# A change to a kernel

A Trainium2 kernel in raw Bass for eight cores. Each change is traced through the code before it is run; then its result is given, and at the end why.

## The inputs

From the reference program:

~~~python
D_MODEL = 1024
BATCH = 8
SEQ = 2048
DEPTH = 1
DEC_BATCH = 16
DEC_SEQ = 16
PAST_LEN = 4096
CHUNK = 64
WINDOW = 128
WIN_CHUNKS = WINDOW // CHUNK
N_HEADS = 16
N_KV_HEADS = 4
HEAD_DIM = 64
GROUP_REP = N_HEADS // N_KV_HEADS
ATTN_WIDTH = N_HEADS * HEAD_DIM
KV_WIDTH = N_KV_HEADS * HEAD_DIM
POOL_WINDOWS = (2, 4, 8, 16)
N_POOL_GROUPS = len(POOL_WINDOWS)
POOL_WIDTH = D_MODEL
POOL_GROUP = POOL_WIDTH // N_POOL_GROUPS
POOL_HIST = max(POOL_WINDOWS) - 1
N_BUCKETS = 32
MAX_DISTANCE = 128
EPS = 1e-6
NEG_INF = -1e30
SPLIT_SIZES = (ATTN_WIDTH, KV_WIDTH, KV_WIDTH, ATTN_WIDTH, POOL_WIDTH, POOL_WIDTH, D_MODEL, D_MODEL)
IN_WIDTH = sum(SPLIT_SIZES)
def setup_inputs(seed: int = 0) -> dict:
    key = jax.random.key(seed)
    ks = jax.random.split(key, 16)
    def nrm(k, shape, scale):
        return jax.random.normal(k, shape, jnp.float32) * scale
    return {
        "x_prompt": nrm(ks[0], (BATCH, SEQ, D_MODEL), 1.0),
        "x_sample": nrm(ks[1], (DEC_BATCH, DEC_SEQ, D_MODEL), 1.0),
        "state_attn_k": nrm(ks[2], (DEPTH, DEC_BATCH, WINDOW, N_KV_HEADS, HEAD_DIM), 1.0),
        "state_attn_v": nrm(ks[3], (DEPTH, DEC_BATCH, WINDOW, N_KV_HEADS, HEAD_DIM), 1.0),
        "state_pool": nrm(ks[4], (DEPTH, DEC_BATCH, POOL_HIST, POOL_WIDTH), 1.0),
        "norm_gain": 1.0 + nrm(ks[5], (DEPTH, D_MODEL), 0.1),
        "w_in": nrm(ks[6], (DEPTH, D_MODEL, IN_WIDTH), D_MODEL ** -0.5),
        "q_norm_gain": 1.0 + nrm(ks[7], (DEPTH, HEAD_DIM), 0.1),
        "k_norm_gain": 1.0 + nrm(ks[8], (DEPTH, HEAD_DIM), 0.1),
        "attn_sinks": nrm(ks[9], (DEPTH, N_HEADS), 1.0),
        "rel_bias": nrm(ks[10], (N_BUCKETS, N_HEADS), 0.5),
        "pool_w": nrm(ks[11], (DEPTH, N_POOL_GROUPS, POOL_GROUP, POOL_GROUP), POOL_GROUP ** -0.5),
        "pool_scale": 1.0 + nrm(ks[12], (DEPTH, POOL_WIDTH), 0.1),
        "w_attn_br": nrm(ks[13], (DEPTH, ATTN_WIDTH, D_MODEL), ATTN_WIDTH ** -0.5),
        "w_pool_br": nrm(ks[14], (DEPTH, POOL_WIDTH, D_MODEL), POOL_WIDTH ** -0.5),
        "w_out": nrm(ks[15], (DEPTH, D_MODEL, D_MODEL), D_MODEL ** -0.5),
    }
~~~

## The kernel

This version passes the check below. Parts that the changes do not touch are left out, as marked.

~~~python
from contextlib import ExitStack
import math
import numpy as np
import concourse.bass as bass
import concourse.mybir as mybir
from concourse.bass_utils import run_bass_kernel_spmd
F32 = mybir.dt.float32
BF16 = mybir.dt.bfloat16
ALU = mybir.AluOpType
AF = mybir.ActivationFunctionType
NCORES = 8
SEQ = 2048
D = 1024
NT = SEQ // 128
NTOK = SEQ + 32
NCH = 5
CH = NTOK // NCH
EPS = 1e-6
RING = 8
GORDER = (3, 2, 1, 0)
NG_GATES = 3
EARLY = 2
FINS_EARLY = 5
EARLY_TILES = (EARLY * CH + 127) // 128
TILES = [[t for t in range(NT + 1) if c * CH < min(t * 128 + 128, NTOK) <= c * CH + CH] for c in range(NCH)]
STORED = [(typ, i) for typ, n in (("k", 2), ("v", 2), ("q", 8), ("ag", 8), ("pu", 8), ("pg", 8), ("ma", 8), ("mp", 8),
                                  ("wa", 8), ("wp", 8), ("wo", 8), ("pw", 2)) for i in range(n)]
NBLK = len(STORED)
SQUARES = ((1, 0, 0, 1), (1, 1, 0, 2), (2, 0, 1, 1), (2, 1, 1, 2), (3, 0, 1, 7), (3, 1, 1, 8), (4, 0, 2, 4), (4, 1, 2, 5))
SUMS = {(0, 3): 1, (0, 4): 2, (1, 3): 1, (1, 4): 2, (1, 9): 1, (2, 0): 2, (2, 6): 1, (2, 7): 2}
MEANS = ((0, 5), (1, 5), (2, 1), (3, 0))
NORMS = {(c, n): range(2 * (n - 6), 2 * (n - 5)) for c in range(2) for n in range(6, 10)}
NORMS.update({(c, n): range(n - 4 + c, n - 3 + c) for c in range(2, 4) for n in range(4 - c, 12 - c)})
STATIC = (("k", 0, 0), ("k", 1, 0), ("v", 0, 0), ("v", 1, 0))
def cols(c):
    return slice(c * CH, (c + 1) * CH)
def tile_cols(t):
    return slice(t * 128, min((t + 1) * 128, NTOK))
class Banks:
    def __init__(self):
        self.n = [0] * 8
        self.i = 0
    def rot(self, lo, n):
        self.i += 1
        return self.use(lo + self.i % n)
    def use(self, b):
        self.n[b] += 1
        return (b, self.n[b])
def plan():
    bk = Banks()
    out = []
    def step(kind, *a, banks=(), blocks=()):
        out.append((kind, a, list(banks), list(blocks)))
    waiting = []
    def unit(typ, i, c):
        step("qa", typ, i, c, banks=[bk.rot(0, 5)], blocks=[(typ, i, 0)])
        waiting.append((typ, i, c))
    def values(t):
        for sq in range(1 if t < NT else 2):
            step("v", t, sq, banks=[bk.use(7)], blocks=[("v", 0, 0), ("v", 1, 0)])
    def mean(c):
        step("ms", c, banks=[bk.use(7)])
    def norms(c, ks):
        for k in ks:
            step("ht", c, k)
    for p in range(4):
        step("sq", 0, p)
    mean(0)
    norms(0, range(8))
    for c in range(NCH):
        for n, (typ, i) in enumerate([("k", 0), ("k", 1)] + [("q", i) for i in range(8)]):
            unit(typ, i, c)
            for cs, p, cw, nw in SQUARES:
                if (cw, nw) == (c, n):
                    step("sq", cs, p)
            if 0 <= n - 4 < len(TILES[c]):
                values(TILES[c][n - 4])
            if (c, n) in SUMS:
                step("tree", c + 1 if (c, n) not in ((1, 9), (2, 6), (2, 7)) else c + 2, SUMS[c, n])
            if (c, n) in MEANS:
                mean(c + 1)
            if (c, n) in NORMS:
                norms(c + 1, NORMS[c, n])
            if len(waiting) == 3:
                step("qb", waiting.pop(0), waiting.pop(0))
        if c == 2:
            step("setup", banks=[bk.use(7)])
    step("toeplitz")
    step("qb", waiting.pop(0), waiting.pop(0))
    def gate(typ, i, c):
        step("gate", typ, i, c, banks=[bk.rot(0, 8)], blocks=[(typ, i, 0)])
    for i in range(8):
        for c in range(NCH):
            gate("pg", i, c)
    def pool_parts(lo, n):
        its = [(lo + k, GORDER[(lo + k) // NCH], (lo + k) % NCH) for k in range(n)]
        for k in range(n + 2):
            if k < n:
                for j in range(2):
                    yield "pu", its[k] + (j,)
            if 0 < k <= n:
                yield "mix", its[k - 1]
            if k < n:
                yield "pre", its[k]
            if k > 1:
                yield "pool", its[k - 2]
    def pool_step(kind, a, banks):
        if kind == "pu":
            it, g, c, j = a
            step("pu", it, g, j, c, banks=[banks()], blocks=[("pu", 2 * g + j, 0)])
        elif kind == "pool":
            step("pool", *a, banks=[banks(), banks()])
        else:
            step(kind, *a)
        return kind in ("pu", "pool")
    gates = [("ag", i, c) for i in range(8) for c in range(NCH)]
    n_pool = NG_GATES * NCH * 3
    n_taken = 0
    for kind, a in pool_parts(0, NG_GATES * NCH):
        if pool_step(kind, a, lambda: bk.rot(0, 8)):
            n_taken += 1
            while gates and (40 - len(gates)) * n_pool < n_taken * 40:
                gate(*gates.pop(0))
    for g in gates:
        gate(*g)
    step("bias")
    items = [(t, 0, kb) for t in range(NT) for kb in range(2)]
    for n in range(4):
        items.insert(2 * EARLY_TILES + 2 + 5 * n, (NT, n // 2, n % 2))
    n_first = 2 * EARLY_TILES
    def dense_bank():
        return bk.rot(4, 4)
    fins = [(c, jb) for jb in range(8) for c in range(EARLY)]
    def early_parts():
        for jb in range(8):
            for c in range(EARLY):
# ... lines 137 to 149 left out
    def early_step(kind, a):
        if kind == "gm1":
            step("gm1", *a, banks=[dense_bank()], blocks=[(("ma", "mp")[a[2]], a[0], 0)])
        elif kind == "br1":
            step("br1", *a, banks=[dense_bank()], blocks=[(("wa", "wp")[a[2]], a[0], 0)])
        elif kind == "fin":
            step("fin", *a, banks=[dense_bank()], blocks=[("wo", a[1], 0)])
        else:
            step(kind, *a)
        return kind != "th"
    first = list(pool_parts(NG_GATES * NCH, (4 - NG_GATES) * NCH))
# ... lines 161 to 163 left out
    def fill(upto, parts, do):
        while parts and (taken[0] < upto or parts[0][0] == "th"):
            taken[0] += do(*parts.pop(0))
    pair = [(0, bk.n[0]), (1, bk.n[1])]
    def scores(item, kt):
        t = item[0]
        if t == 0 and kt == 0:
            return
        step("sc", *item, kt, banks=pair)
    def fill_at(x):
        if x <= 2 * n_first:
            fill(n_one * x / (2 * n_first), first, lambda k, a: pool_step(k, a, dense_bank))
        else:
            fill(n_one + (n_two - 4) * (x - 2 * n_first) / (2 * (len(items) - n_first)), later, early_step)
    scores(items[0], 0)
    scores(items[0], 1)
    for n, item in enumerate(items):
        if n == n_first:
            fill(n_one + 1, first, lambda k, a: pool_step(k, a, dense_bank))
            step("early")
            taken[0] = n_one
        if n + 1 < len(items):
            scores(items[n + 1], 0)
        fill_at(2 * n + 1)
        if n + 1 < len(items):
            scores(items[n + 1], 1)
        od = [bk.use(2), bk.use(3)]
        step("pv", *item, banks=od)
        step("norm", *item, banks=od)
        fill_at(2 * n + 2)
    fill(n_one + n_two + 1, later, early_step)
    step("residual")
    def merge(jb, c):
        step("gm", jb, c, banks=[bk.rot(0, 8), bk.rot(0, 8)], blocks=[("ma", jb, 1), ("mp", jb, 1)])
        step("br", jb, c, banks=[bk.rot(0, 8), bk.rot(0, 8)], blocks=[("wa", jb, 1), ("wp", jb, 1)])
    def final(c):
        for jb in range(8):
            step("fin", c, jb, banks=[bk.rot(0, 8)], blocks=[("wo", jb, 1)])
    fins = fins[FINS_EARLY:]
    for jb in range(8):
        for c in range(EARLY, NCH):
            merge(jb, c)
            if fins:
                a = fins.pop(0)
                step("fin", *a, banks=[bk.rot(0, 8)], blocks=[("wo", a[1], 0)])
    for c in range(EARLY, NCH):
        final(c)
    return out
def build_program():
    nc = bass.Bass("TRN2", target_bir_lowering=False, dynamic_dma_scratch_size=2048)
    def din(name, shape):
        return nc.dram_tensor(name, shape, F32, kind="ExternalInput").ap()
    def dout(name, shape):
        return nc.dram_tensor(name, shape, F32, kind="ExternalOutput").ap()
# ... lines 218 to 235 left out
    scr = nc.dram_tensor("scr", [16, 128 * 384], F32, kind="Internal").ap()
    steps = plan()
    with ExitStack() as es:
        def sb(name, shape, dt):
            return es.enter_context(nc.sbuf_tensor(name, shape, dt))
        def sem(name):
            return es.enter_context(nc.semaphore(name))
# ... lines 243 to 247 left out
        pw_sb = sb("pw_sb", [128, 2, 1024], BF16)
        bd_bf = sb("bd_bf", [128, 128], BF16)
        ones_bf = sb("ones_bf", [128, 64], BF16)
        pars = sb("pars", [128, 37], F32)
# ... lines 252 to 257 left out
        AT = 2080 + 2304 + 2048 + 256 + 256 + 256 + 2048 + 1024 + 1024
        PL = 832 + 3 * 928 + 2 * 928
        arena = sb("arena", [128, AT + PL], F32)
        off = [0]
        def carve(n_f32):
            o = off[0]
            off[0] += n_f32
            return arena[:, o:o + n_f32]
        kT = carve(2080).bitcast(BF16).rearrange("p (b n) -> p b n", b=2)
        vv = carve(2304).bitcast(BF16).rearrange("p (t c) -> p t c", t=18)
        E = carve(2048).bitcast(BF16).rearrange("p (a h q) -> p a h q", a=2, h=16)
        kTst = carve(256).bitcast(BF16).rearrange("p (s b k) -> p s b k", s=2, b=2)
        vst = carve(256).bitcast(BF16).rearrange("p (s c) -> p s c", s=2)
        hist = carve(256).rearrange("p (b s x) -> p b s x", b=8, s=2)
        pt = carve(2048).bitcast(BF16).rearrange("p (i f c) -> p i f c", i=4, f=2)
        praw = carve(1024).bitcast(BF16).rearrange("p (i f c) -> p i f c", i=2, f=2)
        dsb = carve(1024).rearrange("p (i c) -> p i c", i=2)
        mixed = carve(832).bitcast(BF16).rearrange("p (i j c) -> p i j c", i=2, j=2)
        U = carve(2784).rearrange("p (i j c) -> p i j c", i=3, j=2)
        A_, B_ = (carve(928).rearrange("p (j c) -> p j c", j=2) for _ in range(2))
        est = arena[:, AT - 4096:AT].rearrange("p (i c) -> p i c", i=4)
        th1 = arena[:, AT:AT + 1664].bitcast(BF16).rearrange("p (i w c) -> p i w c", i=2, w=4)
        tt = arena[:, AT + 1664:AT + 3328].rearrange("p (i w c) -> p i w c", i=2, w=2)
        z1 = arena[:, AT + 3328:AT + 4992].rearrange("p (w c) -> p w c", w=4)
        pwf = pw_sb[:, :, :].rearrange("p a c -> p (a c)").bitcast(F32)
        xr1 = [arena[:, AT + 4992:AT + 4992 + CH], pwf[:, 0:CH], pwf[:, CH:2 * CH], xrx[:, 0, :], xrx[:, 1, :]]
        xr = arena[:, 0:6 * 4 * CH].rearrange("p (i j c) -> p i j c", i=6, j=4)
        mo = 6 * 4 * CH
        th = arena[:, mo:mo + 2 * CH].bitcast(BF16).rearrange("p (i w c) -> p i w c", i=2, w=2)
        gpf = gp[:, :, :].rearrange("p b n -> p (b n)").bitcast(F32)
        gaf = ga[:, :, :].rearrange("p b n -> p (b n)").bitcast(F32)
        xbuf = [gpf[:, 8 * CH * i:8 * CH * (i + 1)].rearrange("p (k c) -> p k c", k=8) for i in range(2)]
        xbuf.append(arena[:, AT:AT + 8 * CH].rearrange("p (k c) -> p k c", k=8))
        fixed = arena[:, AT + 8 * CH:AT + 8 * CH + 2048].bitcast(BF16).rearrange("p (i c) -> p i c", i=4)
        rst = gpf[:, 16 * CH:20 * CH].rearrange("p (i w c) -> p i w c", i=2, w=2)
        sqf = gaf[:, 0:3328].rearrange("p (k c) -> p k c", k=8)
        sqr = gaf[:, 3328:4160].bitcast(BF16).rearrange("p (i c) -> p i c", i=4)
        rsx = gaf[:, 4160:4992].rearrange("p (i c) -> p i c", i=2)
        kf = gaf[:, 4992:5312].rearrange("p (b c) -> p b c", b=2)
        vo = gaf[:, 5312:6080].rearrange("p (i c) -> p i c", i=3)
        S_sb = gaf[0:16, 6080:6464]
        G_sb = gaf[0:32, 6464:6848]
        tb = gaf[0:32, 6848:6864]
        ones_f = gaf[:, 6864:6992]
        esink = gaf[:, 6992:7072].rearrange("p (i c) -> p i c", i=5)
        eparts = gaf[:, 7072:7088].bitcast(BF16).rearrange("p (i c) -> p i c", i=2)
        psum = es.enter_context(nc.psum_tensor("psum", [128, 8 * 512], F32))
        pb = [psum[:, i * 512:(i + 1) * 512] for i in range(8)]
        pb01 = psum[:, 0:1024].rearrange("p (f c) -> p f c", f=2)
        pb56 = psum[:, 5 * 512:7 * 512].rearrange("p (f c) -> p f c", f=2)
        filled = [sem("filled%d" % i) for i in range(8)]
        emptied = [sem("emptied%d" % i) for i in range(8)]
        w_in = [sem("w_in%d" % i) for i in range(RING)]
        x0_in = [sem("x0_in%d" % i) for i in range(4)]
        x_in = [sem("x_in%d" % i) for i in range(6)]
        fixed_in = [sem("fixed_in%d" % i) for i in range(4)]
        xr_in = [sem("xr_in%d" % i) for i in range(6)]
        y_sent = sem("y_sent")
        xr1_in = [sem("xr1_in%d" % i) for i in range(5)]
        y1_sent = [sem("y1_sent%d" % i) for i in range(5)]
        pw_in = sem("pw_in")
        add1 = sem("add1")
        tail_in = sem("tail_in")
        par_in = sem("par_in")
        rb_in = sem("rb_in")
        inv_in = sem("inv_in")
        cm_in = sem("cm_in")
        ones_done = sem("ones_done")
        esink_done = sem("esink_done")
        xsq_done = sem("xsq_done")
        tree = sem("tree")
        rx_done = sem("rx_done")
        h_done = sem("h_done")
        mean_full = sem("mean_full")
        mean_gone = sem("mean_gone")
        sq_done = sem("sq_done")
        rs_done = sem("rs_done")
        kf_done = sem("kf_done")
        vo_done = sem("vo_done")
        kv_sent = sem("kv_sent")
        s_sent = sem("s_sent")
        toe = sem("toe")
        e_exp = sem("e_exp")
        e_done = sem("e_done")
        st_in = sem("st_in")
        hist_sem = sem("hist_sem")
        o_state = sem("o_state")
        sc_full = sem("sc_full")
        sc_gone = sem("sc_gone")
        pt_full = sem("pt_full")
        th_done = sem("th_done")
        ln_done = sem("ln_done")
        parts = sem("parts")
        rd_done = sem("rd_done")
        o_done = sem("o_done")
        ain = sem("ain")
        halo = sem("halo")
        sums = sem("sums")
        pu_mix = sem("pu_mix")
# ... lines 357 to 361 left out
        for kind, a, banks, blocks in steps:
            at[(kind,) + a] = banks
        def full(key, i=-1):
            b, u = at[key][i]
            return filled[b], u
        def gone(key, i=-1):
            b, u = at[key][i]
            return emptied[b], u
        order, final_step = [], {}
        for si, (kind, a, banks, blocks) in enumerate(steps):
# ... lines 372 to 378 left out
        loads_at = {}
        for i in range(RING, len(order)):
            loads_at.setdefault(final_step[order[i - RING]] + 1, []).append(i)
        units = [u for kind, a, banks, blocks in steps if kind == "qb" for u in a]
# ... lines 383 to 387 left out
        for kind, a, banks, blocks in steps:
# ... lines 389 to 392 left out
        for kind, a, banks, blocks in steps:
            if kind == "sc":
                n_score[a] = len(owner)
                owner.append(a[0:3])
        def ring_block(blk):
            if blk in STATIC:
                return fixed[:, STATIC.index(blk), :].rearrange("p (k c) -> p k c", k=8)
            return ring[:, number[blk] % RING, :].rearrange("p (k c) -> p k c", k=8)
        def item_shape(t, sq):
            return (t * 128, 128) if t < NT else (SEQ + 16 * sq, 16)
        def key_tile(t, sq, kb, kt, hf):
            h = slice(hf * 64, (hf + 1) * 64)
            g = slice((2 * kb + hf) * 64, (2 * kb + hf + 1) * 64)
            if t < NT:
                s = t - 1 + kt
                return kT[h, kb, s * 128:(s + 1) * 128], vv[:, s, g], 128
            if kt == 0:
                return kTst[h, sq, kb, :], vst[:, sq, g], 128
            return kT[h, kb, SEQ + 16 * sq:SEQ + 16 * sq + 16], vv[0:16, NT + sq, g], 16
        def x_load(e, c):
            for p in range(2):
                e.dma_start(out=xbuf[c % 3][:, 4 * p:4 * p + 4, :].rearrange("p k c -> p (k c)"), in_=xT[2 * c + p]).then_inc(x_in[2 * (c % 3) + p], 16)
        def residual(e, n):
            c, jb = early_fins[n]
            e.dma_start(out=xr1[n % 5], in_=xT[2 * c + jb // 4, :, (jb % 4) * CH:(jb % 4 + 1) * CH]).then_inc(xr1_in[n % 5], 16)
        @block.sync
        def _(e):
# ... lines 420 to 428 left out
            for kind, a, banks, blocks in steps:
# ... lines 430 to 434 left out
                elif kind == "toeplitz":
                    e.wait_ge(*gone(("setup",)))
                    e.dma_start(out=scr.rearrange("h (r i) -> h r i", i=384), in_=S_sb.unsqueeze(1).to_broadcast([16, 128, 384])).then_inc(s_sent, 16)
                    e.dma_start(out=hist, in_=hist_in).then_inc(hist_sem, 16)
# ... lines 439 to 459 left out
                elif kind == "residual":
                    e.wait_ge(*full(("pv",) + items[-1]))
                    e.wait_ge(ain, len(items))
                elif kind == "br":
                    jb, c = a
# ... lines 465 to 467 left out
                elif kind == "fin":
# ... lines 469 to 472 left out
                    if c < EARLY:
                        n = early_fins.index(a)
                        e.dma_start(out=dst, in_=xr1[n % 5]).then_inc(y1_sent[n % 5], 16)
                        if n and n + 4 < len(early_fins):
                            e.wait_ge(y1_sent[(n - 1) % 5], 16 * ((n - 1) // 5 + 1))
                            residual(e, n + 4)
                    else:
                        e.dma_start(out=dst, in_=xr[:, i - 4, jb % 4, :]).then_inc(y_sent, 16)
            for i in range(5):
                e.wait_ge(y1_sent[i], 16 * len(early_fins[i::5]))
            e.wait_ge(y_sent, 16 * 24)
            e.wait_ge(kv_sent, 16 * 4)
# ... lines 485 to 487 left out
        def _(e):
            def load(i):
                typ, j, _ = order[i]
                e.dma_start(out=ring[:, i % RING, :], in_=wts[STORED.index((typ, j))]).then_inc(w_in[i % RING], 16)
            e.dma_start(out=bd_bf[:, :], in_=cM).then_inc(cm_in, 16)
            e.memset(ones_f, 1.0 / D).then_inc(ones_done, 1)
            e.memset(ones_bf[:, :], 1.0).then_inc(ones_done, 1)
            def load_fixed(i):
                typ, j, _ = STATIC[i]
                e.dma_start(out=fixed[:, i, :], in_=wts[STORED.index((typ, j))]).then_inc(fixed_in[i], 16)
# ... lines 498 to 512 left out
            for si, (kind, a, banks, blocks) in enumerate(steps):
# ... lines 514 to 517 left out
                if kind == "toeplitz":
                    e.wait_ge(*full(("v", NT, 1)))
                    e.wait_ge(*full(("qa",) + units[-1]))
                    e.wait_ge(h_done, 8 * NCH)
                    e.memset(U[:, 0, :, 0:16], 0.0).then_inc(halo, 1)
                elif kind == "pre":
                    it, g, c = a
                    w, b0 = 2 << g, 2 * g
                    L = 432 if c < NCH - 1 else 464
# ... lines 527 to 537 left out
                    if it < 19:
                        if it >= 2:
                            e.wait_ge(pu_mix, it - 1)
                        if c < NCH - 1:
                            e.tensor_copy(out=U[:, (it + 1) % 3, :, 0:16], in_=Ui[:, :, 416:432]).then_inc(halo, 1)
                        else:
                            e.memset(U[:, (it + 1) % 3, :, 0:16], 0.0).then_inc(halo, 1)
                    e.wait_ge(add1, it + 1)
# ... lines 546 to 556 left out
                    if c == 0:
                        F = A if g in (0, 2) else B
# ... lines 559 to 564 left out
                    e.tensor_tensor(out=mT[:, jb, cols(c)], in0=tt[:, n_m % 2, 0, :], in1=tt[:, n_m % 2, 1, :], op=ALU.add).then_inc(mTd, 1)
                    n_m += 1
                elif kind == "br":
                    jb, c = a
                    e.wait_ge(*gone(("br", jb, c)))
                    e.tensor_tensor(out=mT[:, jb, cols(c)], in0=tt[:, n_m % 2, 0, :], in1=tt[:, n_m % 2, 1, :], op=ALU.add).then_inc(mTd, 1)
                    n_m += 1
        @block.scalar
        def _(e):
            n_q = n_n = n_m = 0
            for kind, a, banks, blocks in steps:
                if kind == "sq":
                    c, p = a
                    if c == 0:
                        ks = slice(2 * p, 2 * p + 2)
                        e.wait_ge(x0_in[p], 16)
                    else:
                        ks = slice(4 * p, 4 * p + 4)
                        e.wait_ge(*full(("ms", c - 1)))
                        e.wait_ge(x_in[2 * (c % 3) + p], 16 * (2 if c == 4 else 1))
                    e.activation(out=sqf[:, ks, :], in_=xbuf[c % 3][:, ks, :], func=AF.Square).then_inc(xsq_done, 1)
                elif kind == "ms":
                    c, = a
                    b, u = banks[0]
                    e.wait_ge(filled[b], u)
                    if c >= 2:
                        e.wait_ge(h_done, 8 * (c - 1))
                    e.activation(out=rsx[:, c % 2, :], in_=pb[b][:, 0:CH], func=AF.Ln, bias=EPS).then_inc(emptied[b], 1)
                    e.wait_ge(emptied[b], u)
                    e.activation(out=rsx[:, c % 2, :], in_=rsx[:, c % 2, :], func=AF.Exp, scale=-0.5).then_inc(rx_done, 1)
                elif kind == "setup":
                    b, u = banks[0]
                    e.wait_ge(filled[b], u)
                    e.activation(out=S_sb, in_=pb[b][0:16, 0:384], func=AF.Copy).then_inc(emptied[b], 1)
                    e.wait_ge(par_in, 16)
                    e.activation(out=esink[:, 0, :], in_=sink_t, func=AF.Exp).then_inc(esink_done, 1)
                elif kind == "qa":
                    b, u = banks[0]
                    n_q += 1
                    e.wait_ge(filled[b], u)
                    if n_q > 4:
                        e.wait_ge(mean_full, (n_q - 5) // 2 + 1)
                    e.activation(out=sqr[:, n_q % 4, :], in_=pb[b][:, 0:CH], func=AF.Square).then_inc(sq_done, 1)
                elif kind == "qb":
                    n = units.index(a[0]) // 2 + 1
                    e.wait_ge(mean_full, n)
                    if n > 2:
                        e.wait_ge(*gone(("qa",) + units[2 * n - 6]))
                        e.wait_ge(*gone(("qa",) + units[2 * n - 5]))
                    e.activation(out=rst[:, n % 2, :, :], in_=pb56[:, :, 0:CH], func=AF.Ln, bias=EPS).then_inc(mean_gone, 1)
                    e.wait_ge(mean_gone, n)
                    e.activation(out=rst[:, n % 2, :, :], in_=rst[:, n % 2, :, :], func=AF.Exp, scale=-0.5).then_inc(rs_done, 1)
                elif kind == "gate":
                    typ, i, c = a
                    b, u = banks[0]
                    e.wait_ge(filled[b], u)
                    if i == 0 and c == 0:
                        e.wait_ge(h_done, 8 * NCH)
                        e.wait_ge(*gone(("qa",) + units[-1]))
                        e.wait_ge(kv_sent, 16 * 4)
                        e.wait_ge(s_sent, 16)
                        e.wait_ge(parts, 7)
                    dst = (ga if typ == "ag" else gp)[:, i, cols(c)]
                    e.activation(out=dst, in_=pb[b][:, 0:CH], func=AF.Silu).then_inc(emptied[b], 1)
                elif kind == "bias":
                    for i, (ab, hh) in enumerate(((0, 0), (0, 1), (1, 0), (1, 1))):
                        e.wait_ge(toe, 16 * 4)
                        e.activation(out=E[:, ab, hh * 8:(hh + 1) * 8, :].rearrange("p h q -> p (h q)"), in_=est[:, i, :], func=AF.Exp).then_inc(e_exp, 1)
                elif kind == "sc":
                    t, sq, kb, kt = a
                    q0, nq = item_shape(t, sq)
                    n = n_score[a]
                    nk = key_tile(t, sq, kb, kt, 0)[2]
                    e.wait_ge(sc_full, n)
                    if n > 2:
                        e.wait_ge(pt_full, n - 2)
                    elif n == 1:
                        e.wait_ge(e_exp, 4)
                    e.activation(out=praw[0:nk, n % 2, :, 0:4 * nq], in_=pb01[0:nk, :, 0:4 * nq], func=AF.Exp, scale=0.125).then_inc(sc_gone, 1)
                elif kind == "norm":
                    t, sq, kb = a
                    q0, nq = item_shape(t, sq)
                    b, u = banks[1]
                    n_n += 1
                    e.wait_ge(filled[b], u)
                    if n_n > 2:
                        e.wait_ge(ain, n_n - 2)
                    ds = dsb[:, n_n % 2, 0:4 * nq]
                    e.activation(out=ds, in_=pb[b][:, 0:4 * nq], func=AF.Ln).then_inc(emptied[b], 1)
                    e.wait_ge(emptied[b], u)
                    e.activation(out=ds, in_=ds, func=AF.Exp, scale=-1.0).then_inc(rd_done, 1)
                elif kind == "pu":
                    it, g, j, c = a
                    b, u = banks[0]
                    e.wait_ge(filled[b], u)
                    if it >= 3:
                        e.wait_ge(pu_mix, it - 2)
                        e.wait_ge(halo, it - 1)
                        e.wait_ge(po_done, 2 * ((it - 3 + 1) // NCH))
                    Uj = U[:, it % 3, j, :]
                    if c < NCH - 1:
                        e.activation(out=Uj[:, 16:16 + CH], in_=pb[b][:, 0:CH], func=AF.Copy).then_inc(emptied[b], 1)
                    else:
                        e.activation(out=Uj[:, 16:400], in_=pb[b][:, 0:384], func=AF.Copy)
                        e.activation(out=Uj[:, 400:464].rearrange("p (s x) -> p s x", s=2)[:, :, 16:32], in_=pb[b][:, 384:416].rearrange("p (s x) -> p s x", s=2), func=AF.Copy).then_inc(emptied[b], 1)
                elif kind == "th":
                    jb, = a
                    e.wait_ge(*gone(("gm1", jb, EARLY - 1, 1)))
                    e.activation(out=z1, in_=z1, func=AF.Ln, bias=1.0).then_inc(ln_done, 1)
                    if jb >= 2:
                        e.wait_ge(*gone(("br1", jb - 2, EARLY - 1, 1)))
                    e.wait_ge(ln_done, jb + 1)
                    e.activation(out=th1[:, jb % 2, :, :], in_=z1, func=AF.Exp, scale=-1.0).then_inc(th_done, 1)
                elif kind == "gm1":
                    jb, c, w = a
# ... lines 680 to 687 left out
                    e.wait_ge(filled[b], u)
                    e.activation(out=z1[:, 2 * c + w, :], in_=pb[b][:, 0:CH], func=AF.Exp, scale=-1.0).then_inc(emptied[b], 1)
                elif kind == "gm":
                    jb, c = a
                    if n_m == 0:
                        e.wait_ge(ain, len(items))
                    for w in range(2):
                        b, u = banks[w]
                        e.wait_ge(filled[b], u)
                        if n_m >= 2:
                            e.wait_ge(*gone(("br",) + merges[2 * 8 + n_m - 2], w))
                        e.activation(out=th[:, n_m % 2, w, :], in_=pb[b][:, 0:CH], func=AF.Tanh, scale=0.5).then_inc(emptied[b], 1)
                    n_m += 1
        @block.vector
        def _(e):
            n_n = n_m = n_vo = 0
            for kind, a, banks, blocks in steps:
# ... lines 705 to 710 left out
                elif kind == "tree":
                    c, p = a
                    n = 4 * (c - 1)
                    if p == 1:
                        e.wait_ge(xsq_done, 4 + 2 * (c - 1) + 1)
                        e.tensor_tensor(out=sqf[:, 0:2, :], in0=sqf[:, 0:2, :], in1=sqf[:, 2:4, :], op=ALU.add).then_inc(tree, 1)
                    else:
                        e.wait_ge(xsq_done, 4 + 2 * (c - 1) + 2)
                        e.tensor_tensor(out=sqf[:, 4:6, :], in0=sqf[:, 4:6, :], in1=sqf[:, 6:8, :], op=ALU.add).then_inc(tree, 1)
# ... lines 720 to 723 left out
                elif kind == "v":
                    t, sq = a
                    n = 128 if t < NT else 16
                    b, u = banks[0]
                    e.wait_ge(filled[b], u)
                    if t >= NT - 1:
                        e.tensor_copy(out=vo[0:n, n_vo, :], in_=pb[b][0:n, 0:256]).then_inc(vo_done, 1)
                        n_vo += 1
                    e.tensor_copy(out=vv[0:n, t + sq, :], in_=pb[b][0:n, 0:256]).then_inc(emptied[b], 1)
                elif kind == "qb":
                    n = units.index(a[0]) // 2 + 1
                    e.wait_ge(rs_done, n)
                    for w, (typ, i, c) in enumerate(a):
                        b, u = at["qa", typ, i, c][0]
                        gcol = kgcol if typ == "k" else qgcol
                        if typ == "k" and c == NCH - 1:
                            e.scalar_tensor_tensor(out=kf[:, i, :], in0=pb[b][:, 256:CH], scalar=gcol, in1=rst[:, n % 2, w, 256:CH], op0=ALU.mult, op1=ALU.mult).then_inc(kf_done, 1)
                        dst = kT[:, i, cols(c)] if typ == "k" else qm[:, i, cols(c)]
                        e.scalar_tensor_tensor(out=dst, in0=pb[b][:, 0:CH], scalar=gcol, in1=rst[:, n % 2, w, :], op0=ALU.mult, op1=ALU.mult).then_inc(emptied[b], 1)
                elif kind == "setup":
                    e.wait_ge(par_in, 16)
                    e.wait_ge(esink_done, 1)
# ... lines 746 to 757 left out
                    e.scalar_tensor_tensor(out=esr[:, :, :, :].rearrange("p b f r -> p (b f r)"), in0=esink[:, 2, :], scalar=emask[:, 2:3], in1=esink[:, 4, :], op0=ALU.mult, op1=ALU.add).then_inc(parts, 1)
                elif kind == "bias":
                    e.wait_ge(e_exp, 4)
                    e.memset(E[0:64, 0, :, 64:128], 0.0).then_inc(e_done, 1)
# ... lines 762 to 787 left out
                elif kind == "pre":
                    it, g, c = a
                    L = 432 if c < NCH - 1 else 464
# ... lines 791 to 799 left out
                elif kind == "mix":
                    it, g, c = a
                    w = 2 << g
                    F = A_ if g in (0, 2) else B_
                    e.wait_ge(add1, it + 1)
                    e.wait_ge(sums, sums_at[a])
                    if it >= 2:
                        e.wait_ge(*full(("pool", it - 2, GORDER[(it - 2) // NCH], (it - 2) % NCH)))
                    n = CH if c < NCH - 1 else 384
                    ins = e.scalar_tensor_tensor(out=mixed[:, it % 2, :, 0:n], in0=F[:, :, 16:16 + n], scalar=1.0 / w, in1=U[:, it % 3, :, 16:16 + n], op0=ALU.mult, op1=ALU.subtract)
                    if c == NCH - 1:
                        for j in range(2):
                            ins = e.scalar_tensor_tensor(out=mixed[:, it % 2, j, 384:416].rearrange("p (s x) -> p s x", s=2),
                                                         in0=F[:, j, 400:464].rearrange("p (s x) -> p s x", s=2)[:, :, 16:32], scalar=1.0 / w,
                                                         in1=U[:, it % 3, j, 400:464].rearrange("p (s x) -> p s x", s=2)[:, :, 16:32], op0=ALU.mult, op1=ALU.subtract)
                    ins.then_inc(pu_mix, 1)
                elif kind == "pool":
                    it, g, c = a
# ... lines 818 to 842 left out
                elif kind == "fin":
# ... lines 844 to 846 left out
                    if c < EARLY:
                        n = early_fins.index(a)
                        e.wait_ge(xr1_in[n % 5], 16 * (n // 5 + 1))
                        xs_ = xr1[n % 5]
                    else:
                        i = 2 * (c - EARLY) + jb // 4
                        e.wait_ge(xr_in[i], 16)
                        xs_ = xr[:, i, jb % 4, :]
                    e.scalar_tensor_tensor(out=xs_, in0=pb[b][:, 0:CH], scalar=1.0 if c < EARLY else 0.5, in1=xs_, op0=ALU.mult, op1=ALU.add).then_inc(emptied[b], 1)
        @block.tensor
        def _(e):
            ready = set()
            def weights(blocks):
                for blk in blocks:
                    if blk in STATIC:
                        e.wait_ge(fixed_in[STATIC.index(blk)], 16)
                    elif blk not in ready:
                        ready.add(blk)
                        e.wait_ge(w_in[number[blk] % RING], 16 * (number[blk] // RING + 1))
            def project(bank, blk, src, c, first=False):
                wb = ring_block(blk)
                b, u = bank
                if u > 1:
                    e.wait_ge(emptied[b], u - 1)
                for kc in range(8):
                    if first:
                        e.wait_ge(h_done, 8 * c + kc + 1)
                    ins = e.matmul(pb[b][:, 0:CH], lhsT=wb[:, kc, :], rhs=src[:, kc, cols(c)], start=(kc == 0), stop=(kc == 7))
                ins.then_inc(filled[b], 1)
            for kind, a, banks, blocks in steps:
                if kind == "ms":
                    c, = a
                    b, u = banks[0]
                    if u > 1:
                        e.wait_ge(emptied[b], u - 1)
                    if c == 0:
                        e.wait_ge(ones_done, 2)
                        for k in range(8):
                            e.wait_ge(xsq_done, k // 2 + 1)
                            ins = e.matmul(pb[b][:, 0:CH], lhsT=ones_f, rhs=sqf[:, k, :], start=(k == 0), stop=(k == 7))
                    else:
                        e.wait_ge(tree, 4 * c)
                        ins = e.matmul(pb[b][:, 0:CH], lhsT=ones_f, rhs=sqf[:, 0, :], start=True, stop=True)
                    ins.then_inc(filled[b], 1)
                elif kind == "setup":
                    b, u = banks[0]
                    e.wait_ge(rb_in, 32)
                    if u > 1:
                        e.wait_ge(emptied[b], u - 1)
                    e.matmul(pb[b][0:16, 0:384], lhsT=tb, rhs=G_sb, start=True, stop=True).then_inc(filled[b], 1)
                elif kind == "qa":
                    typ, i, c = a
                    weights(blocks)
                    project(banks[0], blocks[0], hT, c, typ == "k" and i == 0)
                elif kind == "qb":
                    n = units.index(a[0]) // 2 + 1
                    if n == 1:
                        e.wait_ge(cm_in, 16)
                    else:
                        e.wait_ge(mean_gone, n - 1)
                    e.wait_ge(sq_done, 2 * n)
                    for w in range(2):
                        ins = e.matmul(pb[5 + w][:, 0:CH], lhsT=bd_bf[:, :], rhs=sqr[:, (2 * n - 1 + w) % 4, :], start=True, stop=True)
                    ins.then_inc(mean_full, 1)
                elif kind == "v":
                    t, sq = a
                    n = 128 if t < NT else 16
                    t0 = t * 128 + 16 * sq
                    b, u = banks[0]
                    weights(blocks)
                    if u > 1:
                        e.wait_ge(emptied[b], u - 1)
                    for kc in range(8):
                        wv = fixed[:, 2 + kc // 4, (kc % 4) * 256:(kc % 4 + 1) * 256]
                        ins = e.matmul(pb[b][0:n, 0:256], lhsT=hT[:, kc, t0:t0 + n], rhs=wv, start=(kc == 0), stop=(kc == 7))
                    ins.then_inc(filled[b], 1)
                elif kind == "gate":
                    typ, i, c = a
                    weights(blocks)
                    if typ == "pg" and i == 0 and c == 0:
                        e.wait_ge(mean_gone, len(units) // 2)
                    project(banks[0], blocks[0], hT, c)
                elif kind == "sc":
                    t, sq, kb, kt = a
                    q0, nq = item_shape(t, sq)
                    if t == 0 and kb == 0:
                        e.wait_ge(*gone(("qa",) + units[-1]))
                        e.wait_ge(*gone(("v", NT, 1)))
                    if t == NT:
                        e.wait_ge(st_in, 32)
                    n = n_score[a]
                    if n == 1:
                        for b, u in banks:
                            e.wait_ge(emptied[b], u)
                    else:
                        e.wait_ge(sc_gone, n - 1)
                    for hf in range(2):
                        kk, v_, nk = key_tile(t, sq, kb, kt, hf)
                        ins = e.matmul(pb[hf][0:nk, 0:4 * nq].rearrange("p (r q) -> p r q", r=4), lhsT=kk,
                                       rhs=qm[hf * 64:(hf + 1) * 64, kb * 4:(kb + 1) * 4, q0:q0 + nq], start=True, stop=True)
                    ins.then_inc(sc_full, 1)
                elif kind == "pv":
                    t, sq, kb = a
                    q0, nq = item_shape(t, sq)
                    W = 4 * nq
                    (bo, uo), (bd, ud) = banks
                    if uo > 1:
                        e.wait_ge(emptied[bo], uo - 1)
                    if ud > 1:
                        e.wait_ge(emptied[bd], ud - 1)
                    if a == items[0]:
                        e.wait_ge(parts, 7)
                    for hf in range(2):
                        e.matmul(pb[bd][hf * 64:(hf + 1) * 64, 0:W].rearrange("p (r q) -> p r q", r=4), lhsT=ones_bf[:, :],
                                 rhs=esr[:, kb, hf, :].unsqueeze(2).to_broadcast([128, 4, nq]), start=True, stop=False)
                    kts = [kt for kt in range(2) if a + (kt,) in n_score]
                    for kt in kts:
# ... lines 964 to 967 left out
                        for hf in range(2):
                            kk, v_, nk = key_tile(t, sq, kb, kt, hf)
                            ins = e.matmul(pb[bo][hf * 64:(hf + 1) * 64, 0:W], lhsT=v_, rhs=pt[0:nk, n % 4, hf, 0:W], start=first, stop=last)
                        if last:
                            ins.then_inc(filled[bo], 1)
                        for hf in range(2):
                            ins = e.matmul(pb[bd][hf * 64:(hf + 1) * 64, 0:W], lhsT=ones_bf[0:nk, :], rhs=pt[0:nk, n % 4, hf, 0:W], start=False, stop=last)
                        if last:
                            ins.then_inc(filled[bd], 1)
                elif kind == "pu":
                    it, g, j, c = a
                    weights(blocks)
                    project(banks[0], blocks[0], hT, c)
                elif kind == "pool":
# ... lines 982 to 986 left out
                    for ob in range(2):
# ... lines 988 to 990 left out
                        for kc in range(2):
                            ins = e.matmul(pb[b][:, 0:CH], lhsT=wb[:, g % 2, kc, ob * 128:(ob + 1) * 128], rhs=mixed[:, it % 2, kc, :], start=(kc == 0), stop=(kc == 1))
                        ins.then_inc(filled[b], 1)
                elif kind == "gm1":
                    jb, c, w = a
# ... lines 996 to 1009 left out
                elif kind == "br":
                    jb, c = a
                    weights(blocks)
                    if jb == 0 and c == EARLY:
                        e.wait_ge(ain, len(items))
                    project(banks[0], blocks[0], ga, c)
                    project(banks[1], blocks[1], gp, c)
# ... lines 1017 to 1023 left out
def _bucket_onehot():
# ... lines 1025 to 1034 left out
    G = np.zeros((32, 384), np.float32)
    G[bucket, np.arange(384)] = 1.0
    return G
_CACHE = {}
C_Q, C_K, C_V, C_AG, C_PU, C_PG, C_MA, C_MP = 0, 1024, 1280, 1536, 2560, 3584, 4608, 5632
def _heads(j):
    kb, r = divmod(j, 4)
    return np.concatenate([np.arange(64) + 256 * (2 * kb + hf) + 64 * r for hf in range(2)])
def _lay_weights(win, wa, wp, wo, pw):
    def cut(w, cs):
        return w[:, cs].reshape(8, 128, 128).transpose(1, 0, 2).reshape(128, 1024)
# ... lines 1046 to 1048 left out
    for i, (typ, j) in enumerate(STORED):
        nat = np.arange(128) + 128 * j
        if typ in start:
# ... lines 1052 to 1062 left out
        elif typ == "wp":
            out[i] = cut(wp, nat)
        else:
            out[i] = cut(wo, nat)
    return out
def kernel(x_prompt, x_sample, state_attn_k, state_attn_v, state_pool, norm_gain, w_in,
# ... lines 1069 to 1083 left out
    par[:, 0] = np.tile(f(q_norm_gain)[0], 2)
    par[:, 1] = np.tile(f(k_norm_gain)[0], 2)
# ... lines 1086 to 1128 left out
~~~

## The check

Each version is built for the chip and then run in the instruction-level simulator with its race detector on. The run must end, and the outputs must be finite and agree with the reference within bounds. A version can fail by a data race, a semaphore race, a deadlock, NaN or inf, wrong values, a read of memory that it has not written, or a refusal by the build. The simulator fills memory that was never written with NaN and refuses most reads of bytes that still belong to an earlier tile.

## Change 1, to the kernel above

~~~diff
--- before.py
+++ after.py
@@ -53,13 +53,13 @@
         out.append((kind, a, list(banks), list(blocks)))
     waiting = []
     def unit(typ, i, c):
-        step("qa", typ, i, c, banks=[bk.rot(0, 5)], blocks=[(typ, i, 0)])
+        step("qa", typ, i, c, banks=[bk.rot(0, 6)], blocks=[(typ, i, 0)])
         waiting.append((typ, i, c))
     def values(t):
         for sq in range(1 if t < NT else 2):
-            step("v", t, sq, banks=[bk.use(7)], blocks=[("v", 0, 0), ("v", 1, 0)])
+            step("v", t, sq, banks=[bk.rot(0, 6)], blocks=[("v", 0, 0), ("v", 1, 0)])
     def mean(c):
-        step("ms", c, banks=[bk.use(7)])
+        step("ms", c, banks=[bk.rot(0, 6)])
     def norms(c, ks):
         for k in ks:
             step("ht", c, k)
@@ -84,7 +84,7 @@
             if len(waiting) == 3:
                 step("qb", waiting.pop(0), waiting.pop(0))
         if c == 2:
-            step("setup", banks=[bk.use(7)])
+            step("setup", banks=[bk.rot(0, 6)])
     step("toeplitz")
     step("qb", waiting.pop(0), waiting.pop(0))
     def gate(typ, i, c):
@@ -304,7 +304,7 @@
         psum = es.enter_context(nc.psum_tensor("psum", [128, 8 * 512], F32))
         pb = [psum[:, i * 512:(i + 1) * 512] for i in range(8)]
         pb01 = psum[:, 0:1024].rearrange("p (f c) -> p f c", f=2)
-        pb56 = psum[:, 5 * 512:7 * 512].rearrange("p (f c) -> p f c", f=2)
+        pb67 = psum[:, 6 * 512:8 * 512].rearrange("p (f c) -> p f c", f=2)
         filled = [sem("filled%d" % i) for i in range(8)]
         emptied = [sem("emptied%d" % i) for i in range(8)]
         w_in = [sem("w_in%d" % i) for i in range(RING)]
@@ -611,7 +611,7 @@
                     if n > 2:
                         e.wait_ge(*gone(("qa",) + units[2 * n - 6]))
                         e.wait_ge(*gone(("qa",) + units[2 * n - 5]))
-                    e.activation(out=rst[:, n % 2, :, :], in_=pb56[:, :, 0:CH], func=AF.Ln, bias=EPS).then_inc(mean_gone, 1)
+                    e.activation(out=rst[:, n % 2, :, :], in_=pb67[:, :, 0:CH], func=AF.Ln, bias=EPS).then_inc(mean_gone, 1)
                     e.wait_ge(mean_gone, n)
                     e.activation(out=rst[:, n % 2, :, :], in_=rst[:, n % 2, :, :], func=AF.Exp, scale=-0.5).then_inc(rs_done, 1)
                 elif kind == "gate":
@@ -906,7 +906,7 @@
                         e.wait_ge(mean_gone, n - 1)
                     e.wait_ge(sq_done, 2 * n)
                     for w in range(2):
-                        ins = e.matmul(pb[5 + w][:, 0:CH], lhsT=bd_bf[:, :], rhs=sqr[:, (2 * n - 1 + w) % 4, :], start=True, stop=True)
+                        ins = e.matmul(pb[6 + w][:, 0:CH], lhsT=bd_bf[:, :], rhs=sqr[:, (2 * n - 1 + w) % 4, :], start=True, stop=True)
                     ins.then_inc(mean_full, 1)
                 elif kind == "v":
                     t, sq = a
~~~

### Trace

1. Hunks in order.
 - `unit`: `qa` banks go from `rot(0, 5)` to `rot(0, 6)`.
 - `values`: `v` goes from `use(7)` to `rot(0, 6)`.
 - `mean`: `ms` goes from `use(7)` to `rot(0, 6)`.
 - After c == 2: `setup` goes from `use(7)` to `rot(0, 6)`.
 - The view `pb56` becomes `pb67`, over banks 6 and 7.
 - ScalarE's `qb` reads `pb67`.
 - TensorE's `qb` writes `pb[6 + w]`.
 - Semaphores touched through the (bank, use) pairs: `filled[0..7]` and `emptied[0..7]`.

2. The view. `psum[:, 6 * 512:8 * 512]` is 1024 fp32 columns, exactly banks 6 and 7, the end of PSUM. The matmuls write `pb[6][:, 0:416]` and `pb[7][:, 0:416]`, and the Ln reads the same columns through `pb67[:, :, 0:CH]`. Each matmul fills 416 × 4 = 1664 bytes, inside one 2 KiB bank. The printed `qb` read was the only printed user of `pb56`, and it is renamed. Shapes and names agree.

3. Do banks 6 and 7 collide with another user during the projection phase? `qa`, `v`, `ms` and `setup` now all lie in 0 to 5. The first `gate` steps use `rot(0, 8)` and may take 6 or 7 with u = 1, which skips the `emptied` wait. The line `e.wait_ge(mean_gone, len(units) // 2)` at the first `pg` gate on TensorE comes before all of them, and `mean_gone` is incremented by the Ln that reads the pair. That line closes it.

4. Between successive `qb` steps on banks 6 and 7, TensorE waits `mean_gone` to n − 1 before it overwrites, and ScalarE waits `mean_full` to n before it reads. The order holds in both directions.

5. Does a shared `emptied[b]`, incremented by ScalarE (`ms`, `setup`) and VectorE (`v`, `qb`), mix up counts? TensorE waits `emptied[b]` to u − 1 before use u is written, and the consumer waits `filled[b]` to u before it increments. So use u + 1 cannot raise the count before use u has done so. The `ms` self-wait `e.wait_ge(emptied[b], u)` is met by its own Ln at the earliest. No ambiguity.

6. Is a rotation of six long enough when a `qa` bank is held until its `qb`? The holding rule: `qa` has its `emptied[b]` incremented only by VectorE's `qb` (`scalar_tensor_tensor(out=dst, ...).then_inc(emptied[b], 1)`). That follows `e.wait_ge(rs_done, n)`, which follows ScalarE's `e.wait_ge(mean_full, n)`, which TensorE raises in its own `qb` step. TensorE takes the steps in plan order, so a wait on a `qa` bank placed before that `qb` in the plan cannot be met.

7. Plan order for c = 0. `if len(waiting) == 3` pops two at the end of an iteration. Units 0, 1, 2 give qb(0,1) at n = 2; qb(2,3) comes at n = 4; qb(4,5) at n = 6. Inside an iteration the order is `unit`, squares, `values`, tree, mean, norms, then `qb`.

8. Tiles for c = 0: tile ends 128, 256 and 384 lie in (0, 416], so `TILES[0]` is [0, 1, 2], with `v` at n = 4, 5, 6. `MEANS` holds (0, 5), so `ms` for chunk 1 comes at n = 5 after its `v`.

9. `rot` increments `self.i` first and returns `lo + self.i % 6`. Running it:
 - i = 1: ms 0, bank 1, u 1
 - i = 2: qa 0, bank 2, u 1
 - i = 3: qa 1, bank 3, u 1
 - i = 4: qa 2, bank 4, u 1; then qb(0,1)
 - i = 5: qa 3, bank 5, u 1
 - i = 6: qa 4, bank 0, u 1
 - i = 7: v 0, bank 1, u 2; then qb(2,3)
 - i = 8: qa 5, bank 2, u 2
 - i = 9: v 1, bank 3, u 2
 - i = 10: ms 1, bank 4, u 2
 - i = 11: qa 6, bank 5, u 2
 - i = 12: v 2, bank 0, u 2; then qb(4,5)

10. Waits in that list. v 0 needs `emptied[1]` ≥ 1, given by ScalarE's Ln of ms 0. qa 5 and v 1 need banks 2 and 3, released by qb(0,1), earlier in the plan. ms 1 and qa 6 need banks 4 and 5, released by qb(2,3), also earlier. All of these can be met.

11. v 2 has u = 2 on bank 0. TensorE runs `if u > 1: e.wait_ge(emptied[b], u - 1)`, that is `emptied[0]` ≥ 1. The only earlier use of bank 0 is qa 4. Could anything but qb(4,5) raise `emptied[0]`? ScalarE's `qa` step increments only `sq_done`; VectorE's printed `qb` does it for the units in its pair; no other step so far owns bank 0. So the count is 0 until VectorE runs qb(4,5), with n = 3.

12. VectorE's qb n = 3 needs `rs_done` ≥ 3. ScalarE's needs `mean_full` ≥ 3, and TensorE's third `ins.then_inc(mean_full, 1)` sits after v 2 in its instruction stream. TensorE is blocked at v 2. The cycle is TensorE v 2 → VectorE qb 3 → ScalarE qb 3 → TensorE qb 3 → behind v 2. Nothing breaks it: an engine's stream waits at its `wait_ge`, and the Trainium skill's page on the PSUM and TensorE queues lets only LDWEIGHTS be pulled ahead, with MATMULs in program order.

13. The old plan, for comparison of counts: `v` and `ms` sat on bank 7, and their releases needed no `qb` that lies later in the plan. Only `qa` rotated, over five banks, with at most three units waiting, so a held bank was never reached. The six rotations from qa 4 to v 2 (v 0, qa 5, v 1, ms 1, qa 6, v 2) are what the shared pool adds.

14. Other places, briefly. c = 4 has tiles 13 to 16 and a double `v` at n = 7. From qa at n = 4 the rotations are v, qa, v, qa, v, five in all, so that stretch would pass. From n = 6 they are v, qa, v, v, qa, also five. At c = 1, n = 4 to 6 repeats the c = 0 pattern, since `MEANS` holds (1, 5) and `TILES[1]` has three tiles. In the projection phase the left-out lines around `weights`, `tree` and the VectorE norms do not own bank 0.

15. Weighing. Up to the stall the accesses are ordered by the waits in steps 3 to 5, and no operand is illegal. The circular wait on `emptied[0]` is met in the first chunk and does not depend on timing, so it holds on every schedule. The expected failure is a deadlock at the third `v` step.

Verdict before the run: it deadlocks (chance of passing: 2 in 100).

### Result

The version deadlocked.

~~~text
DeadlockException: Deadlock detected!
simulate(): machine quiescent with 5 timeline(s) still parked — deadlock:
  Core 0: PE waits for ACT, ACT waits for PE.
  Core 0: PE is stuck at I-3515 (EventSemaphore, just before kernel.py:921): emptied0 (Sem108) is 0 and must be >= 1. ACT I-813 (Activation, kernel.py:592) would add 1, but comes 65 instructions after I-748, where ACT is stuck; 45 more instructions would add to it.
  Core 0: ACT is stuck at I-748 (EventSemaphore, just before kernel.py:614): mean_full (Sem168) is 2 and must be >= 3. PE I-3527 (Matmult, kernel.py:909) would add 1, but comes 12 instructions after I-3515, where PE is stuck; 22 more instructions would add to it.
  Core 0: SP is stuck at I-62 (EventSemaphore, just before kernel.py:414): h_done (Sem167) is 8 and must be >= 16. DVE I-2122 (TensorScalarPtr, kernel.py:710) would add 1, but comes 3 instructions after I-2119, where DVE is stuck; 31 more instructions would add to it.
  Core 0: PL is stuck at I-240 (EventSemaphore, just before kernel.py:491): filled2 (Sem102) is 2 and must be >= 11. PE I-3547 (Matmult, kernel.py:874) would add 1, but comes 32 instructions after I-3515, where PE is stuck; 80 more instructions would add to it.
  Core 0: DVE is stuck at I-2119 (EventSemaphore, just before kernel.py:732): filled0 (Sem100) is 1 and must be >= 2. PE I-3523 (Matmult, kernel.py:921) would add 1, but comes 8 instructions after I-3515, where PE is stuck; 44 more instructions would add to it.
~~~

## Trying a fix

Step 11 found it: emptied0 is 0 and must be >= 1 at PE's `v` wait, because bank 0 still belongs to unit qa 4. Step 12's cycle is the message's second half, mean_full at 2 of 3. The rotation has to pass over banks of units still in `waiting`; `ms` and `setup` share the rule.

~~~diff
--- before.py
+++ after.py
@@ -53,12 +53,17 @@
         out.append((kind, a, list(banks), list(blocks)))
     waiting = []
+    def shared():
+        held = [s[2][0][0] for s in out if s[0] == "qa" and s[1] in waiting]
+        while (bk.i + 1) % 6 in held:
+            bk.i += 1
+        return bk.rot(0, 6)
     def unit(typ, i, c):
-        step("qa", typ, i, c, banks=[bk.rot(0, 6)], blocks=[(typ, i, 0)])
+        step("qa", typ, i, c, banks=[shared()], blocks=[(typ, i, 0)])
         waiting.append((typ, i, c))
     def values(t):
         for sq in range(1 if t < NT else 2):
-            step("v", t, sq, banks=[bk.rot(0, 6)], blocks=[("v", 0, 0), ("v", 1, 0)])
+            step("v", t, sq, banks=[shared()], blocks=[("v", 0, 0), ("v", 1, 0)])
     def mean(c):
-        step("ms", c, banks=[bk.rot(0, 6)])
+        step("ms", c, banks=[shared()])
     def norms(c, ks):
         for k in ks:
@@ -85,5 +90,5 @@
                 step("qb", waiting.pop(0), waiting.pop(0))
         if c == 2:
-            step("setup", banks=[bk.rot(0, 6)])
+            step("setup", banks=[shared()])
     step("toeplitz")
     step("qb", waiting.pop(0), waiting.pop(0))
~~~

At most three units wait, so three of the six banks stay free and the search always ends. The third `v` skips bank 0 and takes bank 1, released by the first `v`. Every bank wait now rests on an earlier step of the plan. Skipping moves `bk.i` without adding a use, so counts stay whole; later rotations start at another phase. The remaining risk is a left-out line tied to a bank number. Chance of passing: 90 in 100.

The patched version passed the check.

The run confirms that passing over banks of waiting units ends the deadlock, and that banks 6 and 7 serve the pair; the patched version was not run on a chip. The patch cures the fault and keeps the shared pool. The third `v` now takes bank 1 and waits for the first `v`'s release. The guards on `ms` and `setup` were not tested alone. The forecast's remark on left-out lines tied to a bank number was a guess.

## Why change 1 failed

The deciding rule is from the code: each engine takes its steps in plan order, so TensorE's wait for a bank cannot be met by a release that needs a TensorE instruction of a later step. Before the change `v` and `ms` used bank 7, whose releases come from ScalarE's Ln or VectorE's copy and need no later `qb`. A chip would hang too: the Trainium skill's page on debugging hangs lists unsatisfiable semaphore waits as a cause.

The trace in hindsight. Steps 9, 11 and 12 decided it. The twelve rotations recount correctly, and the message bears out the two counts they lead to.

Step 5 is false where it says "the consumer waits `filled[b]` to u before it increments". For `qa` banks VectorE's `qb` waits only for `rs_done`; `filled[b]` is covered through ScalarE's `qa`, `sq_done` and `mean_full`. The conclusion survives, and the patched version's pass agrees with it.

Step 12 leaves out that VectorE itself is parked earlier, at v 2's `filled0` ≥ 2, as the message shows. TensorE and VectorE therefore also wait for each other directly. The instruction that the message offers for `emptied0`, ACT's at kernel.py:592, is the Ln of a later `ms` step; the release that TensorE's wait is meant for is VectorE's in qb(4,5), as step 11 has it.

Step 13 is false in its last sentence: qa 5 and qa 6 rotated in the old plan too, so of the six rotations the shared pool adds four, v 0, v 1, ms 1 and v 2.

Step 14 names left-out norm lines, but the printed plan gives `ht` no banks. Its c = 4 stretches, five rotations each, recount correctly, but the failing run never reached them.

The failing run tested step 4 for the first two `qb` steps only and did not reach step 3. The patched version keeps the pair on banks 6 and 7 and ran to the end, which bears out both.

To carry over. When steps with an early release are merged into a bank rotation with steps held until a later plan step, count the rotations between each held use and its release step; reaching the pool size before that step is a deadlock if the release needs a later instruction of the engine that waits for the bank.
